# A change to a kernel

A Trainium2 kernel in raw Bass. Each change is traced through the code before it is run; then its result is given, and at the end why.

## The inputs

From the reference program:

~~~python
D_MODEL = 1024
BATCH = 1
SEQ = 1024
DEPTH = 2
CHUNK = 64
HEAD_DIM = 64
N_HEADS = D_MODEL // HEAD_DIM
A_BLOCK = 128
A_GROUP_CH = 128
A_WIDTH = D_MODEL
A_GROUPS = A_WIDTH // A_GROUP_CH
B_HEADS = N_HEADS
IDX_HEADS = 8
IDX_DIM = 64
TOPK_MAX = 256
Q_BLOCK = 128
C_HEADS = N_HEADS
C_KV_HEADS = N_HEADS // 8
WINDOW = 128
WINDOW_CHUNKS = WINDOW // CHUNK
N_BUCKETS = 32
MAX_DISTANCE = 128
D_FF = 4 * D_MODEL
EPS = 1e-6
N_EVEN = (DEPTH + 1) // 2
N_ODD = DEPTH // 2
EVEN_IN_WIDTHS = (A_WIDTH, A_WIDTH, B_HEADS * HEAD_DIM, HEAD_DIM, HEAD_DIM,
                  IDX_HEADS * IDX_DIM, IDX_DIM, IDX_HEADS)
EVEN_OUT_WIDTH = A_WIDTH + B_HEADS * HEAD_DIM
ODD_IN_WIDTH = C_HEADS * HEAD_DIM + 2 * C_KV_HEADS * HEAD_DIM
kernel_name = "hybrid_streaming_gmlp_dsa_swa_block"
_drawn_inputs = setup_inputs
def setup_inputs(seed: int = 0) -> dict:
    key = jax.random.key(seed)
    ks = jax.random.split(key, 16)
    f32 = jnp.float32
    nrm = lambda k, shape, scale: jax.random.normal(k, shape, f32) * scale
    return {
        "x": nrm(ks[0], (BATCH, SEQ, D_MODEL), 1.0),
        "rel_bias": nrm(ks[1], (N_BUCKETS, N_HEADS), 0.5),
        "norm_g": 1.0 + nrm(ks[2], (DEPTH, 4, D_MODEL), 0.05),
        "ffn_w1": nrm(ks[3], (DEPTH, D_MODEL, D_FF), D_MODEL ** -0.5),
        "ffn_w2": nrm(ks[4], (DEPTH, D_FF, D_MODEL), D_FF ** -0.5),
        "ab_w_in": nrm(ks[5], (N_EVEN, D_MODEL, sum(EVEN_IN_WIDTHS)), D_MODEL ** -0.5),
        "ab_w_out": nrm(ks[6], (N_EVEN, EVEN_OUT_WIDTH, D_MODEL), EVEN_OUT_WIDTH ** -0.5),
        "a_w_s": nrm(ks[7], (N_EVEN, A_GROUPS, A_BLOCK, A_BLOCK), A_BLOCK ** -0.5),
        "a_b_s": 1.0 + nrm(ks[8], (N_EVEN, A_GROUPS, A_BLOCK), 0.01),
        "a_ln_g": 1.0 + nrm(ks[9], (N_EVEN, A_WIDTH), 0.05),
        "a_ln_b": nrm(ks[10], (N_EVEN, A_WIDTH), 0.02),
        "c_w_in": nrm(ks[11], (N_ODD, D_MODEL, ODD_IN_WIDTH), D_MODEL ** -0.5),
        "c_w_out": nrm(ks[12], (N_ODD, C_HEADS * HEAD_DIM, D_MODEL), (C_HEADS * HEAD_DIM) ** -0.5),
        "c_sinks": nrm(ks[13], (N_ODD, C_HEADS), 1.0),
    }
def setup_inputs(seed=0):
    import zlib
    import numpy as np
    out = dict(_drawn_inputs(seed))
    spreads = {}
    factors = {}
    for name, (base, spread) in spreads.items():
        noise = np.random.default_rng([zlib.crc32(name.encode()), seed]).standard_normal(out[name].shape)
        drawn = base * np.exp(spread * noise) if base else spread * noise
        out[name] = __import__('jax').numpy.asarray(drawn.astype(out[name].dtype))
    for name, factor in factors.items():
        out[name] = (out[name] * factor).astype(out[name].dtype)
    return out
~~~

## The kernel

This version passes the check below. Parts that the changes do not touch are left out, as marked.

~~~python
import math
import numpy as np
import concourse.bass as bass
from concourse import mybir
F32 = mybir.dt.float32
F32R = mybir.dt.float32r
ALU = mybir.AluOpType
ACT = mybir.ActivationFunctionType
P = 128
T = 1024
D = 1024
FF = 4 * D
HD = 64
HEADS = 16
IDX_HEADS = 8
TOPK = 256
CHUNK = 64
NB = T // P
KT = D // P
GROUPS = 8
HG = 4
# ... lines 22 to 30 left out
FAR = 1.0e38
# ... lines 32 to 34 left out
T_U = T_Q + 8
T_O0 = T_U + 8
T_F0 = T_O0 + 16
T_P1 = T_F0 + 64
T_O1 = T_P1 + 10
T_F1 = T_O1 + 8
T_END = T_F1 + 64
LOOK = 3
# ... lines 43 to 48 left out
A_F0 = A_N1 + 16
A_N2 = A_F0 + 64
A_P1 = A_N2 + 16
A_SM1 = A_P1 + 20
A_N3 = A_SM1 + 2
A_F1 = A_N3 + 16
# ... lines 55 to 63 stand in the diff
SCORES = [(b + e, h) for b in range(2, NB, 2) for h in range(IDX_HEADS) for e in range(2)]
KEYS0 = [b + 1 for b in range(NB)]
KEYS1 = [min(2, b + 1) for b in range(NB)]
C_TOT0 = HG * sum(KEYS0)
# ... lines 68 to 73 stand in the diff
            c_in, c_out, sinks, ident_c, onehot_c, out):
    def at(name, shape, dt, off):
        return nc.alloc_sbuf_tensor_at(name, shape, dt, offset=BASE_KB + off)
    K = 1024
# ... lines 78 to 85 left out
    ident = const("ident", [P, P])
# ... lines 87 to 111 left out
    nsink = const("neg_sinks", [P, HEADS])
# ... lines 113 to 116 left out
    whl = at("w_split", [P, 4, 2, 1024], F32R, 24 * K)
    XT0 = 56 * K
    D0 = 120 * K
# ... lines 120 to 123 left out
    acc = at("acc", [P, NB, D], F32, D0 + 32 * K)
# ... lines 125 to 148 left out
    ls = at("logits", [P, 2, 4, T], F32, XT0)
# ... lines 150 to 154 left out
    pT = at("probs_T", [P, 4, 2, 512], F32R, D0 + 30 * K)
    rec = at("rec_den", [HD, 2, 512], F32, D0 + 26 * K)
    osb = at("attn_out", [HD, 2, 512], F32, D0 + 48 * K)
    ohl = at("attn_out_split", [HD, 2, 2, 512], F32R, D0 + 52 * K)
    bsraw = at("b_s_rows", [33, T], F32, D0 + 74 * K)
    qst1 = at("q_tile1", [P, 4, 4, P], F32R, XT0 + 48 * K)
    q2eo1 = at("q_split1", [P, 2, 2, 512], F32R, D0 + 20 * K)
# ... lines 162 to 173 stand in the diff
    cat_heads = catd.rearrange("k (e d) l t -> d (k e) l t", d=HD)
    def S(name):
        return nc.alloc_semaphore(name)
    passed = {nc.vector.engine: S("passed_v"), nc.gpsimd.engine: S("passed_p"), nc.tensor.engine: S("passed_t")}
    w_raw = [S(f"w_raw{i}") for i in range(4)]
    w_hi, w_lo = S("w_hi"), S("w_lo")
    a_full, a_free = S("a_full"), S("a_free")
    b_full, b_free = S("b_full"), S("b_free")
# ... lines 182 to 187 left out
    h_st = S("h_st")
# ... lines 189 to 197 left out
    q_sp = [S("q_spill0"), S("q_spill1")]
# ... lines 199 to 201 left out
    ao_f, ao_hi, ao_lo, ao_sp = S("ao_f"), S("ao_hi"), S("ao_lo"), S("ao_spill")
# ... lines 203 to 206 left out
    qs_ld = [S(f"qs_ld{i}") for i in range(4)]
    l_full, l_free = S("l_full"), S("l_free")
    mb_ok, far_ok, p_ok = S("mb_ok"), S("far_min_ok"), S("p_ok")
    bm_ok = S("bias_masked")
    ri_ok = S("ri_ok")
    c_full, c_free, c_hi, pv_done = S("c_full"), S("c_free"), S("c_hi"), S("pv_done")
    oh_ok, ol_ok = S("oh_ok"), S("ol_ok")
# ... lines 214 to 219 stand in the diff
        return A_NORM[s] + 8 + 12 * th + j
    def trans_pos(s, th, kt):
        return A_NORM[s] + 12 * th + kt
    def tile_done(n):
        for s, t0 in ((0, 0), (1, T_F0), (2, T_P1), (3, T_F1)):
# ... lines 225 to 232 left out
        if n < T_Q:
            return b_full, B_AV + 8 * ((n - T_AV) // 2 + 1)
        if n < T_U:
# ... lines 236 to 250 stand in the diff
        eng.sem_inc(passed[eng.engine], 1)
    def split_hi(act, n0, i=0, steps=(8, 32)):
        if n0 >= T_END:
            return
        act.wait_ge(w_raw[n0 % 4], 16 * (n0 // 4 + 1) + 32 * i)
        if n0 >= 4:
            sem, count = tile_done(n0 - 4)
            act.wait_ge(sem, count + i * (steps[0] if sem is a_full else steps[1]))
        nc.scalar.activation(whl[:, n0 % 4, 0, :], wraw[:, n0 % 4, :], ACT.Copy).then_inc(w_hi, 1)
    def split_lo(pool, n0, i=0):
        if n0 >= T_END:
            return
        pool.wait_ge(w_hi, n0 + 1 + 8 * i)
        nc.gpsimd.tensor_tensor(whl[:, n0 % 4, 1, :], wraw[:, n0 % 4, :],
                                whl[:, n0 % 4, 0, :].bitcast(F32), ALU.subtract).then_inc(w_lo, 1)
# ... lines 266 to 269 left out
    def load_tile(sp, n0, src, i=0):
        if n0 >= 4:
            sp.wait_ge(w_lo, n0 - 3 + 8 * i)
        dst = wraw[:, n0 % 4, :]
        if len(src.shape) == 3:
            dst = dst.rearrange("p (k m) -> p k m", k=KT)
        sp.dma_start(dst, src).then_inc(w_raw[n0 % 4], 16)
    def tile_src(n):
        if n < T_AV:
            c = [COL_K, COL_IQ, COL_IQ + 128, COL_IQ + 256, COL_IQ + 384, COL_IKW][n]
            return inv[:, :, c:c + P]
        if n < T_Q:
            return inv[:, :, COL_V + P * (n - T_AV):COL_V + P * (n - T_AV + 1)]
        if n < T_U:
            return inv[:, :, COL_Q + P * (n - T_Q):COL_Q + P * (n - T_Q + 1)]
        if n < T_O0:
            return inv[:, :, COL_U + P * (n - T_U):COL_U + P * (n - T_U + 1)]
        if n < T_F0:
            return w_out[P * (n - T_O0):P * (n - T_O0 + 1), :]
        if T_P1 <= n < T_O1:
            c = ([8, 9] + list(range(8)))[n - T_P1] * P
            return cinv[:, :, c:c + P]
        if T_O1 <= n < T_F1:
            return c_out[P * (n - T_O1):P * (n - T_O1 + 1), :]
        lay, j = (0, n - T_F0) if n < T_P1 else (1, n - T_F1)
        assert j < 4
        return w1v[lay, :, :, j * P:(j + 1) * P]
    FIRST = [0, T_F0, T_P1, T_F1]
    def mm(out_ap, stat, mov, start, stop):
        return nc.tensor.matmul(out_ap, stat, mov, start=start, stop=stop)
    def project_tile(pe, n0, na0, i=0, m0=0):
# ... lines 301 to 304 left out
    def project_half(n0, f, th, m0=0):
        s = n0 % 4
        o = ps[0:P - m0, f % 4, :]
        for kt in range(KT):
# ... lines 309 to 327 left out
    def down_chunk(pe, n0, nb0, units, i=0):
        pe.wait_ge(w_lo, n0 + 2 + 8 * i)
        for t in range(NB):
            for half in range(2):
                f = nb0 + 2 * t + half
                pe.wait_ge(b_free, f - 3 + 32 * i)
                o = ps[:, 4 + f % 4, :]
                for j in range(2):
                    sh = hid[:, units[j], 0, t * P:(t + 1) * P]
                    sl = hid[:, units[j], 1, t * P:(t + 1) * P]
                    wh = whl[:, (n0 + j) % 4, 0, half * 512:(half + 1) * 512]
                    wl = whl[:, (n0 + j) % 4, 1, half * 512:(half + 1) * 512]
                    mm(o, sh, wh, j == 0, False)
                    mm(o, sh, wl, False, False)
                    last = mm(o, sl, wh, False, j == 1)
                last.then_inc(b_full, 1)
    def down_unit(n0, f, t, half, j, start, stop):
        o = ps[:, 4 + f % 4, :]
        sh = hid[:, j, 0, t * P:(t + 1) * P]
        sl = hid[:, j, 1, t * P:(t + 1) * P]
        wh = whl[:, (n0 + j) % 4, 0, half * 512:(half + 1) * 512]
        wl = whl[:, (n0 + j) % 4, 1, half * 512:(half + 1) * 512]
# ... lines 350 to 352 left out
    def down_last(pe, n0, s, units_ready):
        nb0 = B_DONE[s] - 16
# ... lines 355 to 390 left out
    def transpose_xn(pe, s, th, k0, k1):
        pe.wait_ge(n_x, 8 * s + 4 * (th + 1))
        for kt in range(k0, k1):
# ... lines 394 to 396 left out
            for j in range(4):
                last = nc.tensor.transpose(ps[:, f % 4, j * P:(j + 1) * P],
                                           xn[:, th, kt, j * P:(j + 1) * P], ident[:])
            last.then_inc(a_full, 1)
    def looped(eng, n, body, peel):
        if n - peel > 0:
            with eng.Fori(0, n - peel, 1) as i:
# ... lines 404 to 411 stand in the diff
        for b in range(NB):
            cst.append(c)
            pos.append(q)
            c += keys[b]
            q += 2 if layer else keys[b]
        return keys + keys[0:1], cst + [c], pos, c, q
    def c_user(layer, b, st, ring):
        keys, cst, pos, ctot, ptot = attn(layer)
        seq = []
        for it in (-1, 0):
# ... lines 422 to 448 left out
    def sp_norm(sp, s):
        if s == 1:
            sp.wait_ge(vl_f, GROUPS)
        else:
            sp.wait_ge(n_h, 8 * (s - 1))
            sp.wait_ge(h_st, 128 * (s - 1))
        row = norm_g[(s - 1) // 2, 1 + 2 * ((s - 1) % 2), :]
        sp.dma_start(gb[:], bcast(row, 1024)).then_inc(gb_ld, 16)
        if s % 2 == 0:
            sp.wait_ge(f_lo, CREDIT + 32 * s)
        src = x if s == 1 else hd
        def load_h(t):
            sp.dma_start(hres[:, t % 4, :], src[t * P:(t + 1) * P, :]).then_inc(h_ld[t], 16)
        for t in range(4):
            load_h(t)
        for t in range(NB):
# ... lines 465 to 468 left out
            sp.dma_start(dst[t * P:(t + 1) * P, :], acc[:, t, :]).then_inc(h_st, 16)
    def bcast(row, n):
# ... lines 471 to 493 stand in the diff
    def sp_ffn(sp, lay, L):
        def body(i):
            for j in range(8):
                if j < 4:
                    load_tile(sp, L["tf"] + 4 + j, w2[lay][bass.ds(i * 512 + j * P, P), :], i)
                elif not isinstance(i, int):
                    load_tile(sp, L["tf"] + 4 + j, w1v[lay, :, :, bass.ds(i * 512 + 512 + (j - 4) * P, P)], i)
                elif L["tf"] == T_F0:
                    load_tile(sp, T_P1 + j - 4, tile_src(T_P1 + j - 4))
        looped(sp, 8, body, 1)
    def load_units(sp, c):
# ... lines 505 to 515 stand in the diff
        def load_gain(g):
            sl = gb[:, 256 * (g % 4):256 * (g % 4) + 256]
            sp.dma_start(sl[:, 0:P], bcast(ln_g[g * P:(g + 1) * P], P)).then_inc(lg_ld[g % 4], 16)
            sp.dma_start(sl[:, P:2 * P], bcast(ln_b[g * P:(g + 1) * P], P)).then_inc(lg_ld[g % 4], 16)
# ... lines 520 to 587 left out
    def pool_program(pool):
# ... lines 589 to 606 left out
        def gains(g):
            vg = gv[:, :, g * P:(g + 1) * P]
            sl = gb[:, 256 * (g % 4):256 * (g % 4) + 256]
# ... lines 610 to 623 left out
        for g in range(GROUPS):
# ... lines 625 to 628 left out
            if g == 0:
                for s in range(2):
                    pool.wait_ge(q_sp[s], 512)
# ... lines 632 to 637 left out
            if g + 3 < GROUPS:
                gains(g + 3)
            pool.wait_ge(b_free, B_SV + 2 * (g + 1))
# ... lines 641 to 646 stand in the diff
        pool_ffn(pool, LAYERS[0])
        pool_norm(pool, 2)
        for n in range(T_P1, T_O1):
            split_lo(pool, n + LOOK)
# ... lines 651 to 660 left out
            if n == T_P1 + 6:
                pool.wait_ge(at_ld, 32)
# ... lines 663 to 668 stand in the diff
        pool_ffn(pool, LAYERS[1])
    def pool_attn(pool, layer):
        g0 = 32 * layer
        keys = attn(layer)[0]
        if layer:
            for s in range(2):
                pool.wait_ge(q_sp[s], 1024)
            pool.wait_ge(l_free, CREDIT + l_base(1) - 1)
        else:
# ... lines 678 to 683 stand in the diff
            end = mask_off(bb) + (bb + 1) * P
            m = masks[:, end - wn:end]
            if b >= 2:
                pool.wait_ge(l_free, CREDIT + l_base(layer) + l_logits(b - 2, 3) + 1 + STEP_L * i)
                own_wait(pool)
            nc.gpsimd.tensor_tensor(mb[:, b % 2, :, 0:wn], bias[:, bass.ds(4 * (i + b // NB), 4), 2 * P - wn:2 * P],
                                    m.unsqueeze(1).to_broadcast([P, 4, wn]), ALU.add).then_inc(mb_ok, 1)
        def body(i, last_step=False):
            for b in range(NB):
                g = g0 + b
                if layer == 0:
                    more = b + 2 < NB or not last_step
                    if more:
# ... lines 697 to 718 stand in the diff
            for j in range(8):
                split_lo(pool, L["tf"] + j + LOOK, i)
        for j in range(8 - LOOK):
            split_lo(pool, L["tf"] + 56 + j + LOOK)
    def act_program(act):
# ... lines 724 to 729 left out
        def squares(src, ss, t):
            nc.scalar.activation(junk[:], src, ACT.Square, scale=0.5 * D ** -0.5, accum_out=ss[:, t:t + 1]).then_inc(n_jk, 1)
            jk[0] += 1
            act.wait_ge(n_jk, jk[0])
        def square_a(t, s):
            act.wait_ge(b_free, B_DONE[s] - 16 + 2 * t + 2)
# ... lines 736 to 745 left out
        def scale(t, s):
            act.wait_ge(n_rb, 4 * (s - 1) + t // 2 + 1)
            nc.scalar.activation(xn[:, 0, :, t * P:(t + 1) * P], acc[:, t, :].rearrange("p (k m) -> p k m", k=KT), ACT.Copy,
                                 scale=rsb[:, t:t + 1]).then_inc(n_x, 1)
        def xn_high(s, th, k0, k1):
            for kt in range(k0, k1):
                f = trans_pos(s, th, kt)
                act.wait_ge(a_full, f + 1)
                nc.scalar.activation(xt[:, th, 0, kt, :], ps[:, f % 4, :], ACT.Identity,
                                     scale=gcol[:, s, kt:kt + 1]).then_inc(a_hi, 1)
# ... lines 756 to 889 left out
        for g in range(GROUPS):
# ... lines 891 to 901 left out
            if g == 0:
# ... lines 903 to 905 left out
                nc.scalar.activation(bs2[32:33, :], bsraw[32:33, :], ACT.Copy).then_inc(bs_hi, 1)
                act.wait_ge(bsr_ok, 2)
            for h in range(2):
                f = B_SV + 2 * g + h
                act.wait_ge(b_full, f + 1)
                nc.scalar.activation(svs[:, h * 512:(h + 1) * 512], ps[:, 4 + f % 4, :], ACT.Copy).then_inc(b_free, 1)
            act.wait_ge(ao_f, g + 1)
            act.wait_ge(a_free, A_U + 2 * g + 2)
# ... lines 914 to 919 stand in the diff
        act_ffn(act, LAYERS[0])
        norm(2)
        act.wait_ge(h_st, 256)
        def evac_p1(k, th, f):
# ... lines 924 to 931 left out
            elif k == 1:
                act.wait_ge(a_free, f)
                nc.scalar.activation(vT1[:, cs], b, ACT.Copy).then_inc(a_free, 1)
            else:
                fq = 2 * (k - 2) + th
                s = fq % 2
                if fq >= 2:
                    act.wait_ge(q_sp[s], 512 + 64 * (fq // 2))
                nc.scalar.activation(q2eo1[:, s, 0, :], b, ACT.Copy, scale=-HD ** -0.5).then_inc(a_hi, 1)
# ... lines 941 to 951 left out
        for k in range(2):
            f = A_SM1 + k
            act.wait_ge(a_full, f + 1)
            for kv in range(2):
# ... lines 956 to 961 stand in the diff
        act_ffn(act, LAYERS[1])
        norm_end(4)
    def act_attn(act, layer, c0):
        g0 = 32 * layer
# ... lines 966 to 975 stand in the diff
            w = keys[b] * P
# ... lines 977 to 983 stand in the diff
                                 bias=nmx[:, s, j:j + 1], accum_out=rsum[:, s, j:j + 1]).then_inc(p_ok, 1)
        def body(i, last_step=False):
            for b in range(NB):
                g = g0 + b
                more = b + 1 < NB or not last_step
                todo = list(range(4)) if more else []
                for st in range(keys[b]):
                    c = c0 + cst[b] + st
# ... lines 992 to 1005 stand in the diff
                    load_q(b + 5, i)
                elif more and not (last_step and b + 5 >= NB):
                    load_q(b + 5 - NB, i + 1)
# ... lines 1009 to 1023 stand in the diff
        def relu_square(f, k, j, th, i=0):
            s = k % 2
            act.wait_ge(a_full, f + 1 + 8 * i)
            act.wait_ge(f_lo, CREDIT + k - 1 + 8 * i)
# ... lines 1028 to 1031 left out
        def body(i, last_step=False):
            for j in range(8):
                if not last_step or j < 8 - LOOK:
                    split_hi(act, L["tf"] + 8 + j + LOOK, i)
                if j < 4:
                    for th in range(2):
                        f = L["af"] + 8 + 2 * j + th
                        k = L["f0"] + 8 + 2 * j + th
                        relu_square(f, k, j, th, i)
                        act.wait_ge(b_full, L["bf"] + 16 * (j // 2 + 1) + 32 * i)
                        square_hid(k, j, th)
# ... lines 1043 to 1045 left out
        for kt in range(KT):
            f = trans_pos(sn, 1, kt)
            act.wait_ge(a_full, f + 1)
            nc.scalar.activation(xt[:, 1, 0, kt, :], ps[:, f % 4, :], ACT.Identity,
                                 scale=gcol[:, sn, kt:kt + 1]).then_inc(a_hi, 1)
# ... lines 1051 to 1059 left out
    def dve_program(dve):
# ... lines 1061 to 1300 left out
        dve_ffn(dve, LAYERS[1], xn_low)
        last_chunk_and_norm(4)
    def dve_attn(dve, layer, c0):
# ... lines 1304 to 1309 stand in the diff
            wn = min(2, bb + 1) * P
            s = b % 2
            n = base_l + l_logits(b, j)
            d = 2 * (n % 2)
            src = ps[:, d:d + 2, :].rearrange("p a n -> p (a n)")
            dve.wait_ge(l_full, n + 1 + STEP_L * i)
            if j == 0:
                dve.wait_ge(l_free, CREDIT + n + STEP_L * i)
                if b:
                    dve.wait_ge(c_full, CREDIT + c0 + cst[b] - keys[b - 1] + i * ctot)
                else:
                    dve.wait_ge(c_full, CREDIT + c0)
                if layer:
                    dve.wait_ge(bm_ok, i + b // NB + 1)
                else:
                    dve.wait_ge(mb_ok, g0 + b + 1 + 8 * i)
            own_wait(dve)
# ... lines 1327 to 1334 stand in the diff
                return
            so_far = FAR
            if w > wn:
                nc.vector.tensor_tensor_reduce(out=ls[:, s, j, 0:w - wn], in0=src[:, 0:w - wn],
                                               in1=masks[:, mask_off(bb):mask_off(bb) + w - wn],
                                               scale=1.0, scalar=FAR, op0=ALU.add, op1=ALU.min,
                                               accum_out=mx[:, s, j:j + 1]).then_inc(far_ok, 1)
                dve.wait_ge(far_ok, 4 * (b - 2) + j + 1 + 4 * (NB - 2) * i)
                own_wait(dve)
                so_far = mx[:, s, j:j + 1]
            nc.vector.tensor_tensor_reduce(out=ls[:, s, j, w - wn:w], in0=src[:, w - wn:w],
# ... lines 1346 to 1351 stand in the diff
        def body(i, last_step=False):
# ... lines 1353 to 1358 stand in the diff
                    q = pos[b] + st
# ... lines 1360 to 1399 stand in the diff
    def dve_ffn(dve, L, xn_low):
        sn = L["stage"]
        def square_low(f, k, j, th, i=0):
            s = k % 2
            dve.wait_ge(a_free, f + 1 + 8 * i)
            dve.wait_ge(f_lo, CREDIT + k - 1 + 8 * i)
            nc.vector.tensor_tensor(sq2[:, s, :], rl2[:, s, :], rl2[:, s, :], ALU.mult).then_inc(f_sq, 1)
# ... lines 1407 to 1411 left out
        def body(i, chunks=2):
            for j in range(4):
                for th in range(2):
                    square_low(L["af"] + 8 + 2 * j + th, L["f0"] + 8 + 2 * j + th, j, th, i)
            for c in range(chunks):
                for t in range(NB):
                    acc_tile(dve, L["bf"] + 32 + 16 * c, t, i)
# ... lines 1419 to 1426 left out
                acc_tile(dve, L["bf"] + 16 * c, t, 0, first=c == 0)
# ... lines 1428 to 1430 left out
    def pe_program(pe):
# ... lines 1432 to 1467 left out
        for cp in range(4):
# ... lines 1469 to 1471 left out
            for t in range(NB):
# ... lines 1473 to 1476 left out
                for kt in range(KT):
# ... lines 1478 to 1480 left out
                    wl = whl[:, s:s + 2, 1, kt * P:(kt + 1) * P]
# ... lines 1482 to 1523 left out
    def qk(stat, kk, w, d, first=0):
        for c in range(0, w, 512):
# ... lines 1526 to 1528 left out
            last = mm(o, stat, kk[:, 1, first + c:first + c + n], False, True)
        return last
    def pe_attn(pe, layer, c0):
        g0 = 32 * layer
# ... lines 1533 to 1538 stand in the diff
        def kv_of(i):
            return (k2b[:, i // 2], v2b[:, i // 2]) if layer else (k2, v2)
        def logits(i, b, j):
            bb = b % NB
            w = keys[b] * P
            n = base_l + l_logits(b, j)
            if j == 0:
                pe.wait_ge(qs_ld[b % 4], 16 * (b // 4 + 1) + 32 * (i + 4 * layer))
# ... lines 1547 to 1552 stand in the diff
            pe.wait_ge(ri_ok, g0 + b + 1 + 8 * i)
            own_wait(pe)
# ... lines 1555 to 1558 left out
        def values(i, b, st):
            g = g0 + b
            c = c0 + cst[b] + st
            q = pos[b] + st
            kt = b + 1 - keys[b] + st
# ... lines 1564 to 1587 stand in the diff
                    if st:
# ... lines 1589 to 1614 stand in the diff
            for c in range(2):
                pe.wait_ge(f_lo, CREDIT + L["f0"] + 8 + 4 * (c + 1) + 8 * i)
                down_chunk(pe, L["tf"] + 12 + 2 * c, L["bf"] + 32 + 16 * c, (2 * c, 2 * c + 1), i)
        def up(i):
            for j in range(4):
                project_tile(pe, L["tf"] + 8 + j, L["af"] + 8 + 2 * j, i)
        project_first(pe, L["stage"])
        for c in range(2):
            pe.wait_ge(f_lo, CREDIT + L["f0"] + 6 + 2 * c)
# ... lines 1624 to 1628 left out
        down_last(pe, L["tf"] + 60, L["stage"] + 1,
                  lambda half: pe.wait_ge(f_lo, CREDIT + L["f0"] + 56 + 4 * (half + 1)))
# ... lines 1631 to 1689 left out
~~~

## The check

Each version is built for the chip and then run in the instruction-level simulator with its race detector on. The run must end, and the outputs must be finite and agree with the reference within bounds. A version can fail by a data race, a semaphore race, a deadlock, NaN or inf, wrong values, a read of memory that it has not written, or a refusal by the build. The simulator fills memory that was never written with NaN and refuses most reads of bytes that still belong to an earlier tile.

## Change 1, to the kernel above

~~~diff
--- before.py
+++ after.py
@@ -55,9 +55,9 @@
 B_AV = 0
 B_SV = B_AV + 32
 B_O0 = B_SV + 16
-B_F0 = B_O0 + 112
+B_F0 = B_O0 + 48
 B_O1 = B_F0 + 240
-B_F1 = B_O1 + 48
+B_F1 = B_O1 + 16
 B_END = B_F1 + 240
 A_NORM = [A_N0, A_N1, A_N2, A_N3]
 B_DONE = [0, B_F0, B_O1, B_F1, B_END]
@@ -68,6 +68,21 @@
 EXP_LAG = [1, 1]
 LEAD = [1, 1]
 CREDIT = 8
+def fill_steps(layer):
+    steps, k = {}, 32 * layer
+    for i in range(HG):
+        for b in range(NB):
+            if layer:
+                n = 1 if 2 * NB < i * NB + b else 0
+            else:
+                n = 0 if b == 0 else 1 if b < 5 else 2
+                if k == 16 * (i // 2 + 1):
+                    n = 0
+            steps[i, b] = list(range(k, k + n))
+            k += n
+    return steps
+FILL = [fill_steps(0), fill_steps(1)]
+FILL_TAIL = [range(32, 32), range(47, 48)]
 def mask_off(b):
     return P * (b * (b + 1) // 2)
 def program(nc, x, rel_bias, norm_g, gain_cols, w1, w2, w_in, w_out, w_s, b_s, ln_g, ln_b,
@@ -162,12 +177,24 @@
     k2b = at("k_split1", [P, 2, 2, T], F32R, D0)
     v2b = at("v_split1", [P, 2, 2, NB, HD], F32R, XT0 + 56 * K)
     vT1 = at("v_T1", [P, T], F32, D0 + 16 * K)
+    logits1 = at("logits1", [P, 2, 4, 264], F32, XT0)
+    exps1 = at("exps1", [P, 2, 4, 264], F32, XT0 + 8448)
+    pT1 = at("probs_T1", [P, 4, 2, 512], F32R, XT0 + 17 * K)
+    osb1 = at("attn_out1", [HD, 2, 512], F32, XT0 + 33 * K)
+    ohl1 = at("attn_out_split1", [HD, 2, 2, 512], F32R, XT0 + 37 * K)
+    rec1 = at("rec_den1", [HD, 2, 512], F32, D0 + 28 * K)
+    fu0 = at("unit_tile", [P, 2, 4, 2, P], F32R, D0 + 68 * K)
+    fu1 = at("unit_tile1", [P, 2, 4, 2, P], F32R, D0 + 20 * K)
+    part = at("part_sum", [P, 2, 512], F32, D0 + 76 * K)
+    first_part = at("first_part", [P, 2, 512], F32, D0 + 80 * K)
+    half_sum = at("half_sum", [P, 4, D], F32, D0 + 68 * K)
     bias1 = at("bias1", [P, HEADS, 2 * P], F32, D0 + 64 * K)
     mask1 = at("mask1", [P, 2 * P], F32, D0 + 84 * K)
     ps = nc.alloc_psum_tensor("ps", [P, 8, 512], F32)
     hd = nc.dram_tensor("h_scratch", (T, D), F32, kind="Internal").ap()
     q2d = nc.dram_tensor("q_scratch", (HG * NB, P, 4, P), F32, kind="Internal").ap()
     catd = nc.dram_tensor("cat_scratch", (16, P, 2, T), F32, kind="Internal").ap()
+    od = nc.dram_tensor("o_scratch", (T, D), F32, kind="Internal").ap()
     k2d = nc.dram_tensor("k_scratch", (P, 2, T), F32, kind="Internal").ap()
     vd = nc.dram_tensor("v_scratch", (P, 2, NB, HD), F32, kind="Internal").ap()
     lined = nc.dram_tensor("line_scratch", (2, HEADS, P, REL_SPAN), F32, kind="Internal").ap()
@@ -214,6 +241,11 @@
     o_ok = S("o_ok")
     o_sp = [S("o_spill0"), S("o_spill1")]
     u_done = S("unit_done")
+    fu_ld = [S("fill_unit_ld0"), S("fill_unit_ld1")]
+    fo_full, fo_free = S("fill_full"), S("fill_free")
+    fo_sp = S("fill_spill")
+    fp_ld = [S("first_part_ld0"), S("first_part_ld1")]
+    od_ld = S("half_sum_ld")
     cat_ld = [S("cat_ld0"), S("cat_ld1")]
     f_sq, f_hi, f_lo = S("f_sq"), S("f_hi"), S("f_lo")
     def first_pos(s, j, th):
@@ -236,15 +268,17 @@
             return a_full, A_Q + 2 * (n - T_Q + 1)
         if n < T_O0:
             return a_full, A_U + 2 * (n - T_U + 1)
+        if n < T_O0 + 8:
+            return fo_full, 16 * ((n - T_O0) // 4 + 1)
         if n < T_F0:
-            return b_full, B_O0 + 16 * ((n - T_O0) // 2 + 1)
+            return b_full, B_O0 + 16 * ((n - T_O0 - 8) // 2 + 1)
         if n < T_P1:
             i, j = divmod(n - T_F0, 8)
             return (a_full, A_F0 + 8 * i + 2 * (j + 1)) if j < 4 else (b_full, B_F0 + 32 * i + 16 * ((j - 4) // 2 + 1))
         if n < T_O1:
             return a_full, A_P1 + 2 * (n - T_P1 + 1)
         if n < T_F1:
-            return b_full, B_O1 + 16 * ((n - T_O1) // 2 + 1)
+            return fo_full, 48
         i, j = divmod(n - T_F1, 8)
         return (a_full, A_F1 + 8 * i + 2 * (j + 1)) if j < 4 else (b_full, B_F1 + 32 * i + 16 * ((j - 4) // 2 + 1))
     def own_wait(eng):
@@ -404,8 +438,8 @@
                 body(i)
         for i in range(n - peel, n):
             body(i)
-    LAYERS = [dict(tf=T_F0, af=A_F0, bf=B_F0, to=T_O0, bo=B_O0, chunks=8, stage=1, f0=0),
-              dict(tf=T_F1, af=A_F1, bf=B_F1, to=T_O1, bo=B_O1, chunks=4, stage=3, f0=64)]
+    LAYERS = [dict(tf=T_F0, af=A_F0, bf=B_F0, to=T_O0, bo=B_O0, first=4, chunks=8, stage=1, f0=0),
+              dict(tf=T_F1, af=A_F1, bf=B_F1, to=T_O1, bo=B_O1, first=2, chunks=4, stage=3, f0=64)]
     def attn(layer):
         keys = KEYS1 if layer else KEYS0
         cst, pos, c, q = [], [], 0, 0
@@ -471,23 +505,63 @@
         return bass.AP(row.tensor, row.offset, [[0, P], [1, n]])
     def sp_attn(sp, layer):
         g0 = 32 * layer
-        def body(i, last_step=False):
+        out_split = ohl1 if layer else ohl
+        units = fu1 if layer else fu0
+        def fill_units(u):
+            grp, t = (0, u - 16) if layer else divmod(u, 8)
+            for l in range(2):
+                sp.dma_start(units[:, u % 2, :, l, :].bitcast(F32),
+                             catd[4 * grp:4 * grp + 4, :, l, t * P:(t + 1) * P].rearrange("k p t -> p k t")).then_inc(fu_ld[u % 2], 16)
+        def od_tile(k):
+            t, half = divmod(k % 16, 2)
+            return od[t * P:(t + 1) * P, half * 512:(half + 1) * 512]
+        def after_fill(k):
+            sp.wait_ge(fo_free, k + 1)
+            u = k // 2
+            if k % 2 and u + 2 < (24 if layer else 16):
+                fill_units(u + 2)
+            if layer:
+                return
+            sp.dma_start(od_tile(k), part[:, k % 2, :]).then_inc(fo_sp, 16)
+            if 16 <= k + 2 < 32:
+                sp.wait_ge(fo_sp, 16 * (k + 2 - 16 + 1))
+                sp.dma_start(first_part[:, k % 2, :], od_tile(k + 2)).then_inc(fp_ld[k % 2], 16)
+        def spill(i, b):
+            sp.wait_ge(ol_ok, CREDIT + g0 + 8 * i + b + 1)
+            first = (2 * i if layer else 2 * i + 8) * 2
+            for l in range(2):
+                sp.dma_start(cat_heads[:, first:first + 4, l, b * P:(b + 1) * P],
+                             out_split[:, b % 2, l, :].bitcast(F32).rearrange("p (j t) -> p j t", j=4)).then_inc(o_sp[b % 2], 16)
+        if layer == 0:
+            sp.wait_ge(ao_sp, 16 * GROUPS)
+            fill_units(0)
+            fill_units(1)
+        for i in range(HG):
             for b in range(NB):
-                if last_step and b == NB - 2:
+                if layer and (i, b) == (2, 0):
+                    for e in range(2):
+                        sp.wait_ge(q_sp[e], 1024)
+                        sp.wait_ge(o_sp[e], 16 + 512 + 256)
+                    fill_units(16)
+                    fill_units(17)
+                if (i, b) == (HG - 1, NB - 2):
                     sp.wait_ge(l_free, CREDIT + l_base(layer) + l_logits(NB - 1, 3) + 1 + STEP_L * i)
-                    for e in range(2 if layer else 0):
-                        sp.wait_ge(o_sp[e], 16 + 512 + 128)
-                    load_units(sp, 0)
-                spill(i, b, i, g0 + b)
-        def spill(i, b, hg, g):
-            sp.wait_ge(ol_ok, CREDIT + g + 1 + 8 * i)
-            first = (2 * hg if layer else 2 * hg + 8) * 2
-            for l in range(2):
-                sp.dma_start(cat_heads[:, bass.ds(first, 4), l, b * P:(b + 1) * P],
-                             ohl[:, b % 2, l, :].bitcast(F32).rearrange("p (j t) -> p j t", j=4)).then_inc(o_sp[b % 2], 16)
-        with sp.Fori(0, HG - 1, 1) as i:
-            body(i)
-        body(HG - 1, True)
+                    for e in range(2):
+                        sp.wait_ge(o_sp[e], 16 + 512 + 384 if layer else 16 + 128)
+                    load_units(sp, 2 if layer else 4)
+                spill(i, b)
+                for k in FILL[layer][i, b]:
+                    after_fill(k)
+                if (i, b) == (0, 1):
+                    for n in range(4, 8):
+                        load_tile(sp, (T_O1 if layer else T_O0) + n, tile_src((T_O1 if layer else T_O0) + n))
+                if not layer and (i, b) == (2, 1):
+                    for n in range(T_O0 + 8, T_O0 + 12):
+                        load_tile(sp, n, tile_src(n))
+                if not layer and (i, b) == (HG - 1, NB - 2):
+                    sp.wait_ge(fo_sp, 16 * 32)
+                    for t in range(4):
+                        sp.dma_start(half_sum[:, t, :], od[t * P:(t + 1) * P, :]).then_inc(od_ld, 16)
     def toeplitz(l, h, n):
         return bass.AP(lined.tensor, (l * HEADS + h) * P * REL_SPAN + P - 1,
                        [[REL_SPAN - 1, P], [P * REL_SPAN, n], [1, 2 * P]])
@@ -505,11 +579,17 @@
         sp.dma_start(hid[:, 2 * (c % 2):2 * (c % 2) + 2].bitcast(F32).rearrange("p k l t -> p k (l t)"),
                      catd[2 * c:2 * c + 2].rearrange("k p l t -> p k (l t)")).then_inc(cat_ld[c % 2], 16)
     def sp_out(sp, L):
-        for c in range(L["chunks"]):
-            if c >= 2:
-                sp.wait_ge(b_full, L["bo"] + 16 * (c - 1))
-            if c:
+        first = L["first"]
+        if first == 2:
+            sp.wait_ge(fo_free, 48)
+        for c in range(first, L["chunks"]):
+            if c >= first + 2:
+                sp.wait_ge(b_full, L["bo"] + 16 * (c - first - 1))
+            if c > first:
                 load_units(sp, c)
+            if c == first and first == 4:
+                for t in range(4, NB):
+                    sp.dma_start(acc[:, t, :], od[t * P:(t + 1) * P, :]).then_inc(od_ld, 16)
             for n in (L["to"] + 2 * c + 4, L["to"] + 2 * c + 5):
                 load_tile(sp, n, tile_src(n))
     def sp_program(sp):
@@ -641,6 +721,7 @@
             nc.gpsimd.tensor_tensor(gu[:], svs[:], gu[:], ALU.mult).then_inc(ao_f, 1)
             pool.wait_ge(ao_hi, g + 1)
             nc.gpsimd.tensor_tensor(aohl[:, 1], gu[:], aohl[:, 0].bitcast(F32), ALU.subtract).then_inc(ao_lo, 1)
+        split_lo(pool, T_O0 + 3)
         pool_attn(pool, 0)
         pool_out(pool, LAYERS[0])
         pool_norm(pool, 1)
@@ -663,6 +744,7 @@
                 for hg in range(HG):
                     rows = bias1[:, 4 * hg:4 * hg + 4, :]
                     nc.gpsimd.tensor_tensor(rows, rows, mask1[:].unsqueeze(1).to_broadcast([P, 4, 2 * P]), ALU.add).then_inc(bm_ok, 1)
+        split_lo(pool, T_O1 + 3)
         pool_attn(pool, 1)
         pool_out(pool, LAYERS[1])
         pool_norm(pool, 3)
@@ -678,6 +760,7 @@
             pool.wait_ge(at_ld0, 16)
             pool.wait_ge(ao_sp, 16 * GROUPS)
             pool.wait_ge(mask_ok, 2)
+        out, out_split = (osb1, ohl1) if layer else (osb, ohl)
         def mask_bias(i, b):
             bb = b % NB
             wn = min(2, bb + 1) * P
@@ -697,22 +780,25 @@
                         mask_bias(i, b + 2)
                     pool.wait_ge(mb_ok, g0 + (b + 3 if more else NB) + 8 * i)
                 pool.wait_ge(oh_ok, g + 1 + 8 * i)
-                nc.gpsimd.tensor_tensor(ohl[:, b % 2, 1, :], osb[:, b % 2, :], ohl[:, b % 2, 0, :].bitcast(F32),
+                nc.gpsimd.tensor_tensor(out_split[:, b % 2, 1, :], out[:, b % 2, :], out_split[:, b % 2, 0, :].bitcast(F32),
                                         ALU.subtract).then_inc(ol_ok, 1)
                 pool.wait_ge(ol_ok, CREDIT + g + 1 + 8 * i)
+                if not layer and i % 2 and b >= NB - 2:
+                    n = T_O0 + 4 * (i // 2 + 1) + 2 * (b - NB + 2)
+                    split_lo(pool, n)
+                    split_lo(pool, n + 1)
         if layer == 0:
             mask_bias(0, 0)
             mask_bias(0, 1)
             pool.wait_ge(mask_ok, 8)
             pool.wait_ge(at_ld, 16)
-        with pool.Fori(0, HG - 1, 1) as i:
-            body(i)
-        body(HG - 1, True)
+        for i in range(HG):
+            body(i, i == HG - 1)
     def pool_norm(pool, s):
         for j in range(LOOK):
             split_lo(pool, FIRST[s] + j)
     def pool_out(pool, L):
-        for n in range(L["to"] + LOOK, L["tf"]):
+        for n in range(L["tf"] - 4, L["tf"]):
             split_lo(pool, n)
     def pool_ffn(pool, L):
         with pool.Fori(0, 7, 1) as i:
@@ -914,6 +1000,7 @@
             if g:
                 act.wait_ge(ao_sp, 16 * g)
             nc.scalar.activation(aohl[:, 0], gu[:], ACT.Copy).then_inc(ao_hi, 1)
+        split_hi(act, T_O0 + 3)
         act_attn(act, 0, 0)
         act_out(act, LAYERS[0])
         norm(1)
@@ -956,6 +1043,7 @@
                 last = nc.scalar.activation(v2b[:, kv, 0, 4 * k:4 * k + 4, :],
                                             ps[:, f % 4, :].rearrange("p (b e d) -> p b e d", b=4, e=2)[:, :, kv, :], ACT.Copy)
             last.then_inc(a_hi, 1)
+        split_hi(act, T_O1 + 3)
         act_attn(act, 1, C_TOT0)
         act_out(act, LAYERS[1])
         norm(3)
@@ -966,10 +1054,12 @@
         base_l = l_base(layer)
         keys, cst, pos, ctot, ptot = attn(layer)
         qt = qst1 if layer else qst
+        probs, den = (pT1, rec1) if layer else (pT, rec)
+        out, out_split = (osb1, ohl1) if layer else (osb, ohl)
         for s_ in range(2):
             act.wait_ge(q_sp[s_], 512 * (layer + 1))
         def load_q(b, hg):
-            act.dma_start(qt[:, b % 4].bitcast(F32), q2d[bass.ds(hg * NB + b, 1)].rearrange("a p j t -> p (a j) t")).then_inc(qs_ld[b % 4], 16)
+            act.dma_start(qt[:, b % 4].bitcast(F32), q2d[hg * NB + b]).then_inc(qs_ld[b % 4], 16)
         for b in range(4):
             load_q(b, 0)
         def exps(i, b, j):
@@ -977,7 +1067,7 @@
             s = b % 2
             act.wait_ge(l_free, CREDIT + base_l + l_logits(b, j) + 1 + STEP_L * i)
             if layer:
-                nc.scalar.activation(ls[:, s, j, 6 * P - w:6 * P + 1], ls[:, s, j, 2 * P - w:2 * P + 1], ACT.Exp, scale=-1.0,
+                nc.scalar.activation(exps1[:, s, j, 2 * P - w:2 * P + 1], logits1[:, s, j, 2 * P - w:2 * P + 1], ACT.Exp, scale=-1.0,
                                      bias=nmx[:, s, j:j + 1], accum_out=rsum[:, s, j:j + 1]).then_inc(p_ok, 1)
                 return
             nc.scalar.activation(ls[:, s, j, 0:w], ls[:, s, j, 0:w], ACT.Exp, scale=-1.0,
@@ -992,14 +1082,14 @@
                     q = pos[b] + st
                     act.wait_ge(c_full, CREDIT + c + 1 + i * ctot)
                     act.wait_ge(pv_done, CREDIT + c0 + c_user(layer, b, st, 4) + 1 + i * ctot)
-                    nc.scalar.activation(pT[:, q % 4, 0, :], ps[:, 4 + q % 2, :], ACT.Copy).then_inc(c_hi, 1)
+                    nc.scalar.activation(probs[:, q % 4, 0, :], ps[:, 4 + q % 2, :], ACT.Copy).then_inc(c_hi, 1)
                     if todo and st >= EXP_LAG[layer]:
                         exps(i, b + 1, todo.pop(0))
                 n = base_l + l_dens(b, last_step)
                 act.wait_ge(l_full, n + 1 + STEP_L * i)
                 act.wait_ge(l_free, CREDIT + n + STEP_L * i)
                 act.wait_ge(o_ok, CREDIT + g - 1 + 8 * i)
-                nc.scalar.activation(rec[:, b % 2, :], ps[0:HD, 2 * (n % 2), :], ACT.Copy).then_inc(l_free, 1)
+                nc.scalar.activation(den[:, b % 2, :], ps[0:HD, 2 * (n % 2), :], ACT.Copy).then_inc(l_free, 1)
                 for j in todo:
                     exps(i, b + 1, j)
                 if b + 5 < NB:
@@ -1009,15 +1099,18 @@
                 act.wait_ge(o_ok, CREDIT + g + 1 + 8 * i)
                 sp_c = 16 + (b // 2) * 32 + 128 * (i + 4 * layer)
                 act.wait_ge(o_sp[b % 2], sp_c)
-                nc.scalar.activation(ohl[:, b % 2, 0, :], osb[:, b % 2, :], ACT.Copy).then_inc(oh_ok, 1)
+                nc.scalar.activation(out_split[:, b % 2, 0, :], out[:, b % 2, :], ACT.Copy).then_inc(oh_ok, 1)
+                if not layer and i % 2 and b >= NB - 2:
+                    n = T_O0 + 4 * (i // 2 + 1) + 2 * (b - NB + 2)
+                    split_hi(act, n)
+                    split_hi(act, n + 1)
         for j in range(4):
             exps(0, 0, j)
         load_q(4, 0)
-        with act.Fori(0, HG - 1, 1) as i:
-            body(i)
-        body(HG - 1, True)
+        for i in range(HG):
+            body(i, i == HG - 1)
     def act_out(act, L):
-        for n in range(L["to"] + LOOK, L["tf"]):
+        for n in range(L["tf"] - 4, L["tf"]):
             split_hi(act, n)
     def act_ffn(act, L):
         sn = L["stage"]
@@ -1304,6 +1397,7 @@
         g0 = 32 * layer
         base_l = l_base(layer)
         keys, cst, pos, ctot, ptot = attn(layer)
+        probs, den, out = (pT1, rec1, osb1) if layer else (pT, rec, osb)
         def logits(i, b, j):
             bb = b % NB
             w = keys[b] * P
@@ -1327,8 +1421,8 @@
             if layer:
                 head = 4 * (i + b // NB) + j
                 if j == 0 and bb < 2:
-                    nc.vector.tensor_copy(ls[:, s, :, 2 * P], nsink[:, head:head + 4])
-                nc.vector.tensor_tensor_reduce(out=ls[:, s, j, 2 * P - w:2 * P], in0=src[:, 0:w],
+                    nc.vector.tensor_copy(logits1[:, s, :, 2 * P], nsink[:, head:head + 4])
+                nc.vector.tensor_tensor_reduce(out=logits1[:, s, j, 2 * P - w:2 * P], in0=src[:, 0:w],
                                                in1=bias1[:, head, 2 * P - w:2 * P],
                                                scale=1.0, scalar=nsink[:, head:head + 1], op0=ALU.add, op1=ALU.min,
                                                accum_out=nmx[:, s, j:j + 1]).then_inc(l_free, 1)
@@ -1346,6 +1440,19 @@
                                            in1=mb[:, s, j, 0:wn],
                                            scale=1.0, scalar=so_far, op0=ALU.add, op1=ALU.min,
                                            accum_out=nmx[:, s, j:j + 1]).then_inc(l_free, 1)
+        def take_fill(k):
+            dve.wait_ge(fo_full, k + 1)
+            t, half = divmod(k % 16, 2)
+            if layer:
+                nc.vector.tensor_copy(acc[:, t, half * 512:(half + 1) * 512], ps[:, 7, :]).then_inc(fo_free, 1)
+                return
+            if k >= 2:
+                dve.wait_ge(fo_sp, 16 * (k - 1))
+            if k < 16:
+                nc.vector.tensor_copy(part[:, k % 2, :], ps[:, 7, :]).then_inc(fo_free, 1)
+                return
+            dve.wait_ge(fp_ld[k % 2], 16 * ((k - 16) // 2 + 1))
+            nc.vector.tensor_tensor(part[:, k % 2, :], ps[:, 7, :], first_part[:, k % 2, :], ALU.add).then_inc(fo_free, 1)
         def denominators(i, b):
             dve.wait_ge(p_ok, 4 * (g0 + b) + 4 + 32 * i)
             nc.vector.reciprocal(rinv[:, b % 2, :], rsum[:, b % 2, :]).then_inc(ri_ok, 1)
@@ -1353,6 +1460,7 @@
             for b in range(NB):
                 g = g0 + b
                 s = b % 2
+                fills = FILL[layer][i, b]
                 todo = list(range(4)) if b + 1 < NB or not last_step else []
                 for st in range(keys[b]):
                     c = c0 + cst[b] + st
@@ -1360,40 +1468,51 @@
                     if todo:
                         logits(i, b + 1, todo.pop(0))
                     dve.wait_ge(c_hi, c + 1 + i * ctot)
-                    nc.vector.tensor_tensor(pT[:, q % 4, 1, :], ps[:, 4 + q % 2, :], pT[:, q % 4, 0, :].bitcast(F32),
+                    nc.vector.tensor_tensor(probs[:, q % 4, 1, :], ps[:, 4 + q % 2, :], probs[:, q % 4, 0, :].bitcast(F32),
                                             ALU.subtract).then_inc(c_free, 1)
                     if st == 0:
                         denominators(i, b)
+                    if st == 2 and len(fills) == 2:
+                        take_fill(fills[0])
                 for j in todo:
                     logits(i, b + 1, j)
+                if fills:
+                    take_fill(fills[-1])
                 dve.wait_ge(pv_done, CREDIT + c0 + cst[b] + keys[b] + i * ctot)
                 dve.wait_ge(l_free, CREDIT + base_l + l_dens(b, last_step) + 1 + STEP_L * i)
                 dve.wait_ge(ol_ok, CREDIT + g - 1 + 8 * i)
-                nc.vector.tensor_tensor(osb[:, s, :], ps[0:HD, 6 + s, :], rec[:, s, :], ALU.mult).then_inc(o_ok, 1)
+                nc.vector.tensor_tensor(out[:, s, :], ps[0:HD, 6, :], den[:, s, :], ALU.mult).then_inc(o_ok, 1)
         for j in range(4):
             logits(0, 0, j)
         dve.wait_ge(l_free, CREDIT + base_l + l_logits(0, 3) + 1)
         dve.sem_inc(l_free, 1)
-        if layer == 0:
-            with dve.Fori(0, HG - 1, 1) as i:
-                body(i)
-        else:
-            for i in range(HG - 1):
-                body(i)
-        body(HG - 1, True)
+        if layer:
+            dve.wait_ge(h_st, 256)
+        for i in range(HG):
+            body(i, i == HG - 1)
+        for k in FILL_TAIL[layer]:
+            take_fill(k)
     def dve_out(dve, L):
-        dve.wait_ge(o_sp[0], 16 + (512 if L["chunks"] == 8 else 1024))
-        dve.wait_ge(o_sp[1], 16 + (512 if L["chunks"] == 8 else 1024))
-        for c in range(L["chunks"] - 2):
+        if L["first"] == 2:
+            dve.wait_ge(fo_free, 48)
+            return
+        dve.wait_ge(o_sp[0], 16 + 512)
+        dve.wait_ge(o_sp[1], 16 + 512)
+        for c in range(2):
             for t in range(NB):
-                acc_tile(dve, L["bo"] + 16 * c, t, 0, first=c == 0)
-    def acc_tile(dve, nb0, t, i, first=False):
+                if c == 0:
+                    dve.wait_ge(od_ld, 16 * (t + 1))
+                acc_tile(dve, L["bo"] + 16 * c, t, 0, other=half_sum if c == 0 and t < 4 else None)
+    def acc_tile(dve, nb0, t, i, first=False, other=None):
         for half in range(2):
             f = nb0 + 2 * t + half
             a = acc[:, t, half * 512:(half + 1) * 512]
             dve.wait_ge(b_full, f + 1 + 32 * i)
             if first:
                 nc.vector.tensor_copy(a, ps[:, 4 + f % 4, :]).then_inc(b_free, 1)
+                continue
+            if other is not None:
+                nc.vector.tensor_tensor(a, ps[:, 4 + f % 4, :], other[:, t, half * 512:(half + 1) * 512], ALU.add).then_inc(b_free, 1)
                 continue
             dve.wait_ge(b_free, f - 15 + 32 * i)
             nc.vector.tensor_tensor(a, a, ps[:, 4 + f % 4, :], ALU.add).then_inc(b_free, 1)
@@ -1533,6 +1652,8 @@
         base_l = l_base(layer)
         keys, cst, pos, ctot, ptot = attn(layer)
         qt = qst1 if layer else qst
+        probs = pT1 if layer else pT
+        units = fu1 if layer else fu0
         if layer == 0:
             pe.wait_ge(o_sp[0], 16)
             pe.wait_ge(o_sp[1], 16)
@@ -1547,6 +1668,35 @@
             pe.wait_ge(l_free, CREDIT + n - 1 + STEP_L * i)
             kk = kv_of(i + b // NB if layer else 0)[0]
             qk(qt[:, b % 4, j, :], kk, w, n % 2, (bb + 1) * P - w).then_inc(l_full, 1)
+        def fill(k, j0, j1):
+            n0 = T_O1 if layer else T_O0 + 4 * (k // 16)
+            u = k // 2
+            half = k % 2
+            if j0 == 0:
+                pe.wait_ge(w_lo, n0 + 4)
+                pe.wait_ge(fu_ld[u % 2], 32 * (u // 2 + 1))
+                pe.wait_ge(fo_free, k)
+                own_wait(pe)
+            for j in range(j0, j1):
+                sh = units[:, u % 2, j, 0, :]
+                sl = units[:, u % 2, j, 1, :]
+                wh = whl[:, (n0 + j) % 4, 0, half * 512:(half + 1) * 512]
+                wl = whl[:, (n0 + j) % 4, 1, half * 512:(half + 1) * 512]
+                mm(ps[:, 7, :], sh, wh, j == 0, False)
+                mm(ps[:, 7, :], sh, wl, False, False)
+                last = mm(ps[:, 7, :], sl, wh, False, j == 3)
+            if j1 == 4:
+                last.then_inc(fo_full, 1)
+        def fill_plan(i, b):
+            fills = FILL[layer][i, b]
+            if len(fills) == 2:
+                return {0: (fills[0], 0, 2), 1: (fills[0], 2, 4), 4: (fills[1], 0, 2), 5: (fills[1], 2, 4)}
+            if not fills:
+                return {}
+            k = fills[0]
+            if keys[b] == 1:
+                return {0: (k, 0, 2), "end": (k, 2, 4)}
+            return {0: (k, 0, 2), min(2, keys[b] - 1): (k, 2, 3), "end": (k, 3, 4)}
         def denominators(i, b, last_step):
             n = base_l + l_dens(b, last_step)
             pe.wait_ge(l_free, CREDIT + n - 1 + STEP_L * i)
@@ -1564,24 +1714,33 @@
             vv = kv_of(i)[1]
             pe.wait_ge(c_free, CREDIT + c + 1 + i * ctot)
             if st == 0:
-                pe.wait_ge(o_ok, CREDIT + g - 1 + 8 * i)
-            o = ps[0:HD, 6 + b % 2, :]
-            mm(o, vv[:, 0, kt, :], pT[:, q % 4, 0, :], st == 0, False)
-            mm(o, vv[:, 0, kt, :], pT[:, q % 4, 1, :], False, False)
-            mm(o, vv[:, 1, kt, :], pT[:, q % 4, 0, :], False, st == keys[b] - 1).then_inc(pv_done, 1)
+                pe.wait_ge(o_ok, CREDIT + g + 8 * i)
+            o = ps[0:HD, 6, :]
+            mm(o, vv[:, 0, kt, :], probs[:, q % 4, 0, :], st == 0, False)
+            mm(o, vv[:, 0, kt, :], probs[:, q % 4, 1, :], False, False)
+            mm(o, vv[:, 1, kt, :], probs[:, q % 4, 0, :], False, st == keys[b] - 1).then_inc(pv_done, 1)
         def body(i, last_step=False):
             for b in range(NB):
                 g = g0 + b
                 todo = list(range(4)) if b + 1 < NB or not last_step else []
+                fills = fill_plan(i, b)
                 for _ in range(LEAD[layer] if todo else 0):
                     logits(i, b + 1, todo.pop(0))
+                if 0 in fills:
+                    fill(*fills[0])
                 pe.wait_ge(p_ok, 4 * g + 4 + 32 * i)
                 for st in range(keys[b]):
                     q = pos[b] + st
+                    if st and st in fills:
+                        fill(*fills[st])
                     pe.wait_ge(c_free, CREDIT + c0 + c_user(layer, b, st, 2) + 1 + i * ctot)
                     for j in range(4):
-                        first = (6 - keys[b] if layer else 0) + st
-                        last = nc.tensor.transpose(ps[:, 4 + q % 2, j * P:(j + 1) * P], ls[:, b % 2, j, first * P:(first + 1) * P], ident[:])
+                        if layer:
+                            first = 2 - keys[b] + st
+                            e = exps1[:, b % 2, j, first * P:(first + 1) * P]
+                        else:
+                            e = ls[:, b % 2, j, st * P:(st + 1) * P]
+                        last = nc.tensor.transpose(ps[:, 4 + q % 2, j * P:(j + 1) * P], e, ident[:])
                     last.then_inc(c_full, 1)
                     if todo:
                         logits(i, b + 1, todo.pop(0))
@@ -1589,26 +1748,26 @@
                         values(i, b, st - 1)
                 for j in todo:
                     logits(i, b + 1, j)
+                if "end" in fills:
+                    fill(*fills["end"])
                 denominators(i, b, last_step)
                 values(i, b, keys[b] - 1)
         for j in range(4):
             logits(0, 0, j)
         pe.wait_ge(l_full, base_l + l_logits(0, 3) + 1)
         pe.sem_inc(l_full, 1)
-        if layer == 0:
-            with pe.Fori(0, HG - 1, 1) as i:
-                body(i)
-        else:
-            for i in range(HG - 1):
-                body(i)
-        body(HG - 1, True)
+        for i in range(HG):
+            body(i, i == HG - 1)
+        for k in FILL_TAIL[layer]:
+            fill(k, 0, 4)
     def pe_out(pe, L):
+        first = L["first"]
         def units(c):
-            pe.wait_ge(cat_ld[c % 2], 16 * (c // 2 + 1) + (64 if L["chunks"] == 4 else 0))
-        pe.wait_ge(o_ok, CREDIT + (32 if L["chunks"] == 8 else 64))
-        for c in range(L["chunks"] - 2):
+            pe.wait_ge(cat_ld[c % 2], 16 * ((c - first) // 2 + 1) + (32 if first == 2 else 0))
+        pe.wait_ge(o_ok, CREDIT + (32 if first == 4 else 64))
+        for c in range(first, L["chunks"] - 2):
             units(c)
-            down_chunk(pe, L["to"] + 2 * c, L["bo"] + 16 * c, (2 * (c % 2), 2 * (c % 2) + 1))
+            down_chunk(pe, L["to"] + 2 * c, L["bo"] + 16 * (c - first), (2 * (c % 2), 2 * (c % 2) + 1))
         down_last(pe, L["tf"] - 4, L["stage"], lambda half: units(L["chunks"] - 2 + half))
     def pe_ffn(pe, L):
         def chunks(i):
~~~

### Trace

1. Hunks in order.
- Constants: B_O0 span 112 to 48, B_O1 span 48 to 16. `fill_steps`, `FILL`, `FILL_TAIL` are new.
- New SBUF tiles: logits1, exps1, pT1, osb1, ohl1 in the XT0 area; rec1, fu0, fu1, part, first_part, half_sum in the D0 area. New DRAM `od`.
- New semaphores: fu_ld, fo_full, fo_free, fo_sp, fp_ld, od_ld. `tile_done` is remapped.
- SP: sp_attn unrolled with fills, sp_out starts at `first`.
- Pool and ACT: splits of output weights move into attention.
- DVE: `take_fill`, bank 7 for fills, bank 6 alone for the values, `dve_out`.
- PE: `fill`, `fill_plan`, `values`, `pe_out`.

2. Fill counts, layer 0. Per i: b=0 gives 0, b=1..4 gives 1 each, b=5..7 gives 2 each, 10 in all. i=0: k=0..9. i=1: k=10..13 for b=1..4, b=5 takes 14,15, then k=16 equals 16*(0+1), so b=6,7 take none. i=2: the bound is 32; k=16..25. i=3: 26..29, then 30,31, then k=32 gives none. FILL_TAIL[0] is empty. Total 32. Layer 1: k starts at 32; n=1 when i*8+b > 16, that is 17..31, 15 fills, k=32..46; the tail is 47. This agrees.

3. B counts. Layer 0 has chunks 4..7, so 4*16=64 minus the last 16: B_O0+48 is where down_last begins? `down_last` has `nb0 = B_DONE[s] - 16`. Before: 8 chunks, 6 down_chunks = 96, plus 16 = 112. Now 2 down_chunks = 32, plus 16 = 48. Layer 1: 0 plus 16 = 16. Both agree. A ring index f%4 is kept, since 48 and 16 are multiples of 4. Old `b_free` of banks 4..7 at attention's end: bank 7 is used by fills, and `pe_out` must see it free. Layer 0 `down_chunk` uses `ps[:, 4 + f % 4]` after `b_free` f-3, which says nothing about fills.

4. Does the first output chunk collide with fill 31 in bank 7? PE order: fill 31 at i=3,b=5, DVE take at b=5. PE later waits `o_ok >= CREDIT+32`, which DVE increments after that take in order; DVE's b=7 product follows copy 31 in its own stream. The read of bank 7 is one DVE instruction before several others; through the p_ok chain, and SP waits on fo_free too. In layer 1, tail fill 47 is taken after the last o_ok. `down_last` with nb0 = B_O1 uses f%4: banks 4..7. Its first units wait `cat_ld`, and for c=2 the load came from `load_units(sp, 2)` at (3,6). Its bank 7 write is the fourth f. Does anything order it after fo_free 48? down_last is partly left out: it waits w_lo for tiles T_O1+4..7. `split_hi` of n=T_O1+4 waits tile_done(T_O1) = fo_full 48, which PE itself gives. The copy 47 on DVE is not covered by that.

5. Other cover for that edge. In `pe_out` for c=2, `units(2)` needs cat_ld[0] from load_units(2), issued before the fills end. `units(3)` needs load_units(3) by `sp_out`, which begins `if first == 2: sp.wait_ge(fo_free, 48)`. So unit chunk 3 is loaded after copy 47. down_last calls `units_ready(half)` for both halves; where it stands between the matmuls is left out. The visible part of `down_unit` has separate start and stop and a j argument, and the pe_ffn lambda waits `56 + 4 * (half + 1)`. The original with 4 banks held open: four f's with the first unit pair, then the second pair. The first four f's would write banks 4..7 with chunk 2's units before `units_ready(1)` is asked. So is bank 7 written while DVE reads fill 47?

6. Timing and waits in that window: the w_lo wait for T_O1+4 requires ACT split_hi after fo_full 48 (`act_out`: for n in tf-4..tf), then Pool split_lo. DVE: `take_fill(47)` waits fo_full 48 and copies. A race detector looks for ordering, not time. The lead-in to b_free: `pe.wait_ge(b_free, f-3)` is satisfied from layer 0. So the ordering PE bank 7 write after DVE copy 47 would have to come from the omitted lines or from ACT/Pool observing DVE. ACT's act_out waits only what split_hi shows: w_raw and fo_full. w_raw of T_O1+4..7 was loaded at (0,1). Thus no printed chain carries fo_free 48 to PE before units(half 1).

7. Could down_last wait for both halves first? The parameter `units_ready` taken as a function of half suggests per-half calls. In ffn layer the half waits are f_lo 60 and 64, finer than one wait. In the order (t-groups, half, j), the first group writes banks 4..7 with half 0, and the second half accumulates in the same banks. The whole of lines 355 to 390 are unseen, so the order within is undecided. The dve_out return after `fo_free,48` does not help PE.

8. PSUM bank 6 hand-over: `values` st=0 waits `o_ok >= CREDIT + g + 8i`, the product of block g-1. DVE's product of block b waits pv_done for all of b. PE's values(b,0) comes after. No cycle: DVE product b-1 needs pv_done, l_dens, ol_ok two back. PE issues logits and transposes of b first, and `fill` at 0 needs fo_free k. DVE takes fill k-1 before product b-1; PE finished k-1 in block b-1 or earlier. Good.

9. Deadlock check at two fills, b=7. PE: fill0 at st 0,1; fill1 at st=4,5, waiting fo_free k+1. DVE takes fills[0] at st==2, after c_hi for st 2, which needs PE transpose 2, issued before 4. Closed. With b=5, keys 6, st 5 exists. Single fill, b=1: keys 2, min(2,1)=1. Distinct keys. For fill b=1 in layer 0, unit k needs fo_sp 16(k-1), given by SP after_fill(k-2). SP issue order: at (i,b) it waits ol_ok first, then fo_free. take_fill(k) at block b with two fills: k's fo_sp needs fills k-2, belonging to the previous block or before. SP after spill(b-1). ol_ok(b-1) needs the DVE product b-1, already issued. Closed.

10. fp_ld: for k=16, loaded by after_fill(14); waits fo_sp 16*(1) for row 0. fo_sp counts share one stream: k=0's spill and k=1's can both be in flight, yet after_fill(14) comes after DVE's fill 14 which waited fo_sp 16*13, so all up to 13 or so have landed. k+2-16+1=1 is stale but DVE's wait covers it. take_fill's wait fo_sp 16*(k-1) at k=2 wants 16: fill 0's spill. Could fill 1's DMA supply part? SP issues fill 1's spill once fo_free 2. With two in flight, increments of spill 1 can mix into the count of 16, so the wait does not certify spill 0. At k=2 (b=3), after_fill(1) may already be issued by SP, so both in flight. The Trainium skill's DMA page says exactly that two DMAs in flight on one semaphore can fill the count before the earlier one lands.

11. Does anything else certify spill 0 before DVE writes part[0] at k=2? SP issues after_fill(1) with no wait on fo_sp. `fill_units` gives fu_ld after, on its own queue, not ordering. The fill 2 matmul waits fu_ld[1] 32 only. So fo_sp>=16 can be met by spill 1's partial increments: a wait different increments can meet. Other streams separate: o_sp has two semaphores, w_raw four; `fu_ld` two, `fp_ld` two. h_st waits on whole totals. od_ld however also is one semaphore waited per t: `dve.wait_ge(od_ld, 16 * (t + 1))` with four acc loads in flight together.

12. The od_ld case is certain on every schedule: four DMAs for acc tiles 4..7 are issued back to back by SP in sp_out, DVE waits 80, 96, 112 on them. This wait at 80 can be met by the loads of tiles 4..7 mixed; no other wait separates them.

13. The rest is brief. Layer 1 bank 7 first fill waits fo_free 32, past. half_sum at D0+68K, 16 KiB, overlaps part (76K) and first_part (80K): SP waits fo_sp 512, which follows all fills. fu0 68K..76K is read by fill 31, which precedes. Closed.

14. Forecast: the new shared semaphores od_ld and fo_sp are awaited at intermediate values while several DMAs that feed them are in flight, which is met in layer 0's attention (fo_sp at k=2) and again in dve_out. The bank 7 edge after fill 47 comes later and stays undecided. The likeliest first failure is a semaphore race.

Verdict before the run: it fails with a semaphore race (chance of passing: 22 in 100).

### Result

The version failed with a semaphore race.

~~~text
SemaphoreRace: DVE (I-5961) waits for semaphore $196 fill_spill >= 16, which can be met by SP (I-360) (incremented it to 16) and also by SP (I-375) (incremented it to 32): on hardware the wait may pass after either.
~~~

## Why change 1 failed

Another version passed the same check. Against the failing version (the hunks that bear on the fault; 3 others are left out):

~~~diff
--- before.py
+++ after.py
@@ -243,9 +243,9 @@
     u_done = S("unit_done")
     fu_ld = [S("fill_unit_ld0"), S("fill_unit_ld1")]
     fo_full, fo_free = S("fill_full"), S("fill_free")
-    fo_sp = S("fill_spill")
+    fo_sp = [S("fill_spill0"), S("fill_spill1")]
     fp_ld = [S("first_part_ld0"), S("first_part_ld1")]
-    od_ld = S("half_sum_ld")
+    od_ld = [S(f"half_sum_ld{t}") for t in range(NB)]
     cat_ld = [S("cat_ld0"), S("cat_ld1")]
     f_sq, f_hi, f_lo = S("f_sq"), S("f_hi"), S("f_lo")
     def first_pos(s, j, th):
@@ -522,9 +522,9 @@
                 fill_units(u + 2)
             if layer:
                 return
-            sp.dma_start(od_tile(k), part[:, k % 2, :]).then_inc(fo_sp, 16)
+            sp.dma_start(od_tile(k), part[:, k % 2, :]).then_inc(fo_sp[k % 2], 16)
             if 16 <= k + 2 < 32:
-                sp.wait_ge(fo_sp, 16 * (k + 2 - 16 + 1))
+                sp.wait_ge(fo_sp[k % 2], 16 * ((k + 2 - 16) // 2 + 1))
                 sp.dma_start(first_part[:, k % 2, :], od_tile(k + 2)).then_inc(fp_ld[k % 2], 16)
         def spill(i, b):
             sp.wait_ge(ol_ok, CREDIT + g0 + 8 * i + b + 1)
@@ -559,9 +559,10 @@
                     for n in range(T_O0 + 8, T_O0 + 12):
                         load_tile(sp, n, tile_src(n))
                 if not layer and (i, b) == (HG - 1, NB - 2):
-                    sp.wait_ge(fo_sp, 16 * 32)
+                    for e in range(2):
+                        sp.wait_ge(fo_sp[e], 16 * 16)
                     for t in range(4):
-                        sp.dma_start(half_sum[:, t, :], od[t * P:(t + 1) * P, :]).then_inc(od_ld, 16)
+                        sp.dma_start(half_sum[:, t, :], od[t * P:(t + 1) * P, :]).then_inc(od_ld[t], 16)
     def toeplitz(l, h, n):
         return bass.AP(lined.tensor, (l * HEADS + h) * P * REL_SPAN + P - 1,
                        [[REL_SPAN - 1, P], [P * REL_SPAN, n], [1, 2 * P]])
@@ -1447,7 +1448,7 @@
                 nc.vector.tensor_copy(acc[:, t, half * 512:(half + 1) * 512], ps[:, 7, :]).then_inc(fo_free, 1)
                 return
             if k >= 2:
-                dve.wait_ge(fo_sp, 16 * (k - 1))
+                dve.wait_ge(fo_sp[k % 2], 16 * (k // 2))
             if k < 16:
                 nc.vector.tensor_copy(part[:, k % 2, :], ps[:, 7, :]).then_inc(fo_free, 1)
                 return
~~~

`sp.dma_start(od_tile(k), part[:, k % 2, :]).then_inc(fo_sp, 16)` puts both slots of `part` on one semaphore. Layer 0 has fill 0 at b=1, fill 1 at b=2 and fill 2 at b=3. SP issues spill 1 after `fo_free` 2 without waiting for spill 0.

Before DVE refills `part[:, 0, :]` for k=2, it runs `dve.wait_ge(fo_sp, 16 * (k - 1))`, that is 16. Spill 0 raises the count to 16 and spill 1 to 32, with nothing ordering spill 1's increments after that wait or after spill 0's increments. This is the pair in the message (I-360, I-375; that they are spills 0 and 1 is inferred from the values).

The deciding rule is in the message, and the Trainium skill's DMA page gives the mechanism: sixteen engines each add 1 independently, so spill 1's early increments can complete the 16 while part of spill 0 is unfinished.

The repair gives `fo_sp[k % 2]` and waits `16 * (k // 2)`. Spill k+2 is issued only after DVE has waited for spill k, so no two share a semaphore in flight. SP's final wait becomes 256 on each of the two. This is a cure.

A chip can be harmed: DVE may overwrite `part[:, 0, :]` while spill 0 still reads it, leaving wrong data in `od` (not run).

The trace in hindsight. The forecast was right, and steps 10 and 11 decided it with the reported wait, k=2 at 16.

False in step 10: "so all up to 13 or so have landed" and "DVE's wait covers it". Fill 14 waits 16*13=208, at most thirteen spills' worth (0 to 12), and on the shared count it certifies no particular spill, spill 0 included.

False in step 11: "waits fu_ld[1] 32 only"; `fill` also waits `w_lo` n0+4 and `fo_free` 2, though neither covers spill 0. "on its own queue" is false as well: SP issues the `fill_units` loads and the spills from the same queue. The step's conclusion stands, because the `fu_ld[1]` wait counts only unit 1's loads, which SP issues before spill 0.

The second fault, `od_ld` in step 12, follows from the code but was not reached; the passing version has one semaphore per t. The bank 7 doubt in steps 4 to 7 rested on left-out `down_last` lines. Neither the result nor the printed hunks settle it.

To carry over. When a double-buffered DMA spill is added, check whether the next slot's spill can be in flight while an engine waits for an intermediate count on the same semaphore. If so, and nothing orders that spill's increments after the wait or after the counted increments, the count does not say which slot has been read out.
